# A change to a kernel

A Trainium2 kernel in Tile. Each change is traced through the code before it is run; then its result is given, and at the end why.

## The inputs

From the reference program:

~~~python
D_MODEL = 2048
BATCH = 1
SEQ = 256
DEPTH = 2
N_MIXERS = 2
N_POOL_LAYERS = (DEPTH + 1) // 2
N_ATTN_LAYERS = DEPTH // 2
EPS = 1e-6
POOL_WINDOWS = (2, 4, 8, 16)
N_POOL_GROUPS = 4
POOL_GROUP_DIM = D_MODEL // N_POOL_GROUPS
POOL_IN = 2 * D_MODEL
N_HEADS = 16
HEAD_DIM = D_MODEL // N_HEADS
ATTN_WIDTH = N_HEADS * HEAD_DIM
ROT_DIM = HEAD_DIM // 4
IDX_HEADS = 16
IDX_DIM = 64
IDX_ROT = IDX_DIM // 4
ROPE_THETA = 500000.0
TOP_K_MAX = 256
Q_BLOCK = 128
ATTN_SPLITS = (ATTN_WIDTH, 2 * ATTN_WIDTH, 3 * ATTN_WIDTH, 4 * ATTN_WIDTH,
               4 * ATTN_WIDTH + IDX_HEADS * IDX_DIM,
               4 * ATTN_WIDTH + IDX_HEADS * IDX_DIM + IDX_DIM)
ATTN_IN = 4 * ATTN_WIDTH + IDX_HEADS * IDX_DIM + IDX_DIM + IDX_HEADS
DEPTH_2 = 1
M_HEADS = 4
M_HEAD_DIM = 256
M_WIDTH = M_HEADS * M_HEAD_DIM
M_CHUNK = 128
CONV_WIDTH = 4
A_HEADS = 8
A_HEAD_DIM = 128
A_WIDTH = A_HEADS * A_HEAD_DIM
MOBA_BLOCK = 256
MOBA_TOPK = 3
ROPE_THETA_2 = 10000.0
D_FF = 4 * D_MODEL
def setup_inputs(seed=0):
    out = dict(first_inputs(seed))
    for name, value in second_inputs(seed + 1).items():
        if name != "x":
            out[name + "_2"] = value
    return out
def setup_inputs(seed=0):
    import zlib
    import numpy as np
    out = dict(_drawn_inputs(seed))
    spreads = {}
    factors = {'norm_g': 4.995, 'conv_b_2': 8.0, 'i_bias_2': 64.0}
    for name, (base, spread) in spreads.items():
        noise = np.random.default_rng([zlib.crc32(name.encode()), seed]).standard_normal(out[name].shape)
        drawn = base * np.exp(spread * noise) if base else spread * noise
        out[name] = __import__('jax').numpy.asarray(drawn.astype(out[name].dtype))
    for name, factor in factors.items():
        out[name] = (out[name] * factor).astype(out[name].dtype)
    return out
~~~

## The kernel

This version passes the check below. Parts that the changes do not touch are left out, as marked.

~~~python
from contextlib import ExitStack
from collections import deque
import numpy as np
import concourse.bass as bass
import concourse.tile as tile
from concourse import mybir
F32 = mybir.dt.float32
F32R = mybir.dt.float32r
I32 = mybir.dt.int32
AF = mybir.ActivationFunctionType
OP = mybir.AluOpType
AX = mybir.AxisListType
D = 2048
T = 256
EPS = 1e-6
BIG = 1.0e30
PIECE = 2048
NATIVE = (2, 5)
HALF = PIECE // 2
NBLK = 31
COLS = [("c", 16), ("ng0", 16), ("ng1", 16), ("mb0", 48), ("mb1", 48), ("ps", 16), ("fg", 16),
        ("pre", 16), ("cw", 64), ("cb", 16), ("mn", 8), ("post", 16), ("fpre", 16), ("fpost", 16)]
COFF = {}
_o = 0
for _n, _w in COLS:
    COFF[_n] = _o
    _o += _w
NCOLS = _o
KC = [("ident", 128), ("caus", 384), ("tri", 256), ("fix", 32), ("freq", 88)]
KOFF = {}
# ... lines 31 to 34 left out
NKC = _o
KO_A = [8192, 8704, 0, 2048, 4096, 512, 2560, 4608]
def shape_constants():
    k = np.zeros((128, NKC), np.float32)
    p = np.arange(128)[:, None]
    j = np.arange(128)[None, :]
    def put(name, a):
        k[:, KOFF[name]:KOFF[name] + a.shape[1]] = a
    put("ident", (p == j).astype(np.float32))
    caus = np.concatenate([j <= p, np.ones((128, 128), bool), j <= p], 1)
    put("caus", caus.astype(np.float32))
    put("tri", (p <= np.arange(T)[None, :]).astype(np.float32))
    fix = np.ones((128, 32), np.float32)
    o = 0
    for w in (2, 4, 8, 16):
        fix[:, o:o + w] = (np.float32(w) / np.arange(1, w + 1, dtype=np.float32))[None]
        o += w
    put("fix", fix)
    f = np.float32
    q = f(500000.0) ** (-np.arange(16, dtype=f) * f(2) / f(32))
    i = f(500000.0) ** (-np.arange(8, dtype=f) * f(2) / f(16))
    a = f(1) / (f(10000.0) ** (np.arange(0, 128, 2, dtype=f) / f(128)))
    put("freq", np.broadcast_to(np.concatenate([q, i, a]).astype(f), (128, 88)))
    return k
def plan():
    st = []
    def mod(l, part, nb):
        return [("mod", l, part, nb, q) for q in range(8)]
    def weave(main, extra, ratio):
        out, x, acc = [], deque(extra), 0.0
        for m in main:
            out.append(m)
            acc += ratio
            while x and acc >= 1.0:
                out.append(x.popleft())
                acc -= 1.0
        return out + list(x)
    m0 = [mod(0, 0, b) for b in range(4)]
    m1 = [mod(1, 0, b) for b in range(4)]
    g0 = mod(0, 2, 0) + mod(0, 2, 1)
    g1 = mod(1, 2, 0) + mod(1, 2, 1)
    pin = [[("pin", b, c) for c in range(8)] for b in range(4)]
    st += m0[0]
    for b in range(3):
        st += weave(pin[b], m0[b + 1], 1.5)
    st += weave(pin[3], g0[:7], 0.9)
    st += weave([("grp", g) for g in range(4)], g0[7:10], 0.8)
    pout = [("pout", c, kb) for c in range(8) for kb in range(2)]
    st += weave(pout, g0[10:] + m1[0], 0.8)
    ain = [[("ain", b, c) for c in range(8)] for b in range(4)]
    for b in range(3):
        st += weave(ain[b], m1[b + 1], 1.5)
    st += ain[3]
    st += [("akw",)]
    def A(kind, off):
        return [(kind, off, q) for q in range(4)]
    def B(kind, c0, n):
        return [(kind, c, kb) for c in range(c0, c0 + n) for kb in range(2)]
    r = B("agate", 0, 4)
    for g in (2, 3):
        r += A("aq", g) + A("ak", g) + A("av", g) + B("agate", 2 * g, 2)
    st += weave(r, g1, 0.5)
    st += [("aout", 0, 0), ("aout", 1, 0), ("aout", 0, 1), ("aout", 1, 1)]
    st += [("aout", c, kb) for c in range(2, 8) for kb in range(2)]
    st += B("mo", 0, 4) + B("mq", 0, 4) + B("mk", 0, 4)
    st += [("sif",)]
    st += A("mv", 0) + A("mv", 1)
    st += B("gm", 0, 8)
    st += [("bm", c, 0) for c in range(8)]
    for g in range(2):
        st += A("bq", g) + A("bk", g) + A("bv", g)
    st += B("ga", 0, 8)
    st += [("ba", c, 0) for c in range(8)]
    st += [("sout", c, kb) for c in range(8) for kb in range(2)]
    def up(b):
        return [("up", b, c, kb) for c in range(4) for kb in range(2)]
    def down(b):
        return [("down", b, c) for c in range(8)]
    u = up(0)
    st += [u[0], u[2], u[1], u[3]] + u[4:]
    for b in range(1, 8):
        st += up(b) + down(b - 1)
    st += down(7)
    return st
def where(s):
    k = s[0]
    if k == "mod":
        _, l, part, nb, q = s
        if part == 0:
            return ("mod_w", l), q * 2, 2, (D + nb * 512, nb * 512), 512
        return ("mod_w", l), q * 2, 2, (2 * D + nb * 1024, 2 * D + nb * 1024 + 512), 512
    if k == "pin":
        return ("pool_w_in", 0), s[1] * 4, 4, s[2] * 512, 512
    if k == "grp":
        return ("pool_w_grp", s[1]), 0, 4, 0, 512
    if k == "ain":
        return ("attn_w_in", 0), s[1] * 4, 4, KO_A[s[2]], 512
    A = {"aq": ("attn_w_in", 0), "ak": ("attn_w_in", 2048), "av": ("attn_w_in", 4096),
         "mv": ("w_in_2", 2048), "bq": ("w_in_2", 4104), "bk": ("w_in_2", 5128), "bv": ("w_in_2", 6152)}
    if k in A:
        w, o = A[k]
        return (w, 0), s[2] * 4, 4, o + s[1] * 512, 512
    B = {"pout": ("pool_w_out", 0), "agate": ("attn_w_in", 6144), "aout": ("attn_w_out", 0),
         "mq": ("w_in_2", 0), "mk": ("w_in_2", 1024), "mo": ("w_in_2", 3072),
         "gm": ("w_in_2", 7176), "ga": ("w_in_2", 9224), "bm": ("w_branch_m_2", 0),
         "ba": ("w_branch_a_2", 0), "sout": ("w_out_2", 0)}
    if k in B:
        w, o = B[k]
        return (w, 0), s[2] * 8, 8, o + s[1] * 256, 256
    if k == "up":
        return ("w_up_2", 0), s[3] * 8, 8, s[1] * 1024 + s[2] * 256, 256
    if k == "down":
        return ("w_down_2", 0), s[1] * 8, 8, s[2] * 256, 256
    return None
def block_kernel(ctx, tc, xT, ws, cols, kc, wkw, wif, bif, pos, pos2, yT, stop=None, probe=None, mark=None):
    nc = tc.nc
    V, S, G, TE = nc.vector, nc.scalar, nc.gpsimd, nc.tensor
    const = ctx.enter_context(tc.tile_pool(name="const", bufs=1))
    hlp = ctx.enter_context(tc.tile_pool(name="hl", bufs=5))
    blk = ctx.enter_context(tc.tile_pool(name="blk", bufs=NBLK))
    w2 = ctx.enter_context(tc.tile_pool(name="w2", bufs=7))
    sm = ctx.enter_context(tc.tile_pool(name="sm", bufs=6))
    pmm = ctx.enter_context(tc.tile_pool(name="pmm", bufs=2, space=bass.MemoryType.PSUM))
    psd = ctx.enter_context(tc.tile_pool(name="psd", bufs=4, space=bass.MemoryType.PSUM))
    ctx.enter_context(tc.manual_schedule())
    def b4(shape, dt=F32, name="b"):
        return blk.tile(shape, dt, tag="b", name=name)
    def t2(name="t2"):
        return w2.tile([128, 2, T], F32, tag="w", name=name)
    def ps1(name="ps"):
        return psd.tile([128, 512], F32, tag="s", name=name)
    kt_ = const.tile([128, NKC], F32, name="kconst")
    ct_ = const.tile([128, NCOLS], F32, name="cols")
    bif_t = const.tile([128, 8], F32, name="bif")
    pos_t = const.tile([128, 4], I32, name="pos")
    nc.sync.dma_start(out=ct_, in_=cols)
    X = []
    def load_x():
        for i in range(4):
            x_ = b4([128, 4, T], name="x")
            nc.sync.dma_start(out=x_, in_=xT[:, i])
            X.append(x_)
    S.dma_start(out=kt_, in_=kc)
    S.dma_start(out=bif_t, in_=bif)
    S.dma_start(out=pos_t[:, 0:2], in_=pos)
    S.dma_start(out=pos_t[:, 2:4], in_=pos2)
    def K(name, n=None):
        w = dict(KC)[name]
        return kt_[:, KOFF[name]:KOFF[name] + (n or w)]
    def col(name, i):
        o = COFF[name] + i
        return ct_[:, o:o + 1]
    def colr(name, i, n):
        o = COFF[name] + i
        return ct_[:, o:o + n]
    ident = K("ident")
    ones = K("caus")[:, 128:256]
    def o1(name):
        return sm.tile([128, T], F32, tag="o1", bufs=6, name=name)
    def s384(name):
        return sm.tile([128, 384], F32, tag="att", bufs=6, name=name)
    def xt(kt):
        return X[kt // 4][:, kt % 4]
    def xt2(c):
        return X[c // 2][:, (c % 2) * 2:(c % 2) * 2 + 2]
    steps = plan()
    if stop is not None:
        steps = steps[:stop(steps)]
    nsteps = len(steps)
    raw, hl = {}, {}
    ptr = {"dma": 0, "pre": 0, "ws": 0}
    LEAD = 5
    def is_mm(s):
        return s[0] != "mod"
    def native(s):
        return s[0] in ("pin", "ain") and s[2] in NATIVE
# ... lines 211 to 223 left out
    def split_half(j):
        n = {"akw": 640, "sif": 64}.get(steps[j // 2][0], HALF)
        h = hlp.tile([128, HALF], F32R, tag="h", name="wh")
        l = hlp.tile([128, HALF], F32R, tag="l", name="wl")
        r = raw.pop(j)[:, :n]
        S.activation(out=h[:, :n], in_=r, func=AF.Copy)
        V.tensor_tensor(out=l[:, :n], in0=r, in1=h[:, :n].bitcast(F32), op=OP.subtract)
        hl[j] = (h, l)
    def ahead(depth):
        while True:
# ... lines 234 to 251 left out
            if not moved:
                break
    def weights(i, nk, n):
        hv = [hl.pop(2 * i), hl.pop(2 * i + 1)]
        def get(k):
            a, k = divmod(k, nk // 2)
            return tuple(w[:, k * n:k * n + n] for w in hv[a])
        return get
    post = []
    def flush():
        for f in post:
            f()
        post.clear()
    def mmB(P, xs, W, nk, k0, first, last):
        for k in range(nk):
            x = xs(k0 + k)
            h, l = W(k)
            for j in range(2):
                w = slice(j * 128, j * 128 + 128)
                TE.matmul(out=P[:, j], lhsT=h[:, w], rhs=x.rearrange("p a t -> p (a t)"),
                          start=first and k == 0, stop=False, skip_group_check=True)
                TE.matmul(out=P[:, j, T:], lhsT=l[:, w], rhs=x[:, 0], start=False,
                          stop=last and k == nk - 1, skip_group_check=True)
        flush()
    def mmN(P, xs, W, k0):
        g = dict(skip_group_check=True)
        for k in range(4):
            x = xs(k0 + k)
            h, l = W(k)
            for j in range(4):
                w = slice(j * 128, j * 128 + 128)
                o = P[:, j // 2, (j % 2) * T:(j % 2) * T + T]
                TE.matmul(out=o, lhsT=h[:, w], rhs=x[:, 0], start=k == 0 and j % 2 == 0, stop=False, **g)
                TE.matmul(out=o, lhsT=h[:, w], rhs=x[:, 1], start=False, stop=False, **g)
                TE.matmul(out=o, lhsT=l[:, w], rhs=x[:, 0], start=False, stop=k == 3, **g)
        flush()
    def mmN1(P, r):
        for k in range(4):
            x = st["hf"][:, k]
            for j in range(4):
                w = (k % 2) * 512 + j * 128
                TE.matmul(out=P[:, j // 2, (j % 2) * T:(j % 2) * T + T], lhsT=r[k // 2][:, w:w + 128], rhs=x,
                          start=k == 0 and j % 2 == 0, stop=k == 3, skip_group_check=True)
        flush()
    def mmA1(P, r):
        for k in range(4):
            x = st["hf"][:, k]
            for t in range(2):
                TE.matmul(out=P[:, t], lhsT=x[:, t * 128:t * 128 + 128],
                          rhs=r[k // 2][:, (k % 2) * 512:(k % 2) * 512 + 512], start=k == 0, stop=k == 3)
        flush()
    def mmA(P, xs, W, nk, n, k0, first, last):
        for k in range(nk):
            x = xs(k0 + k)
            h, l = W(k)
            for t in range(2):
                ts = slice(t * 128, t * 128 + 128)
                o = P[:, t, :n]
                a, z = first and k == 0, last and k == nk - 1
                TE.matmul(out=o, lhsT=x[:, 0, ts], rhs=h, start=a, stop=False)
                TE.matmul(out=o, lhsT=x[:, 0, ts], rhs=l, start=False, stop=False)
                TE.matmul(out=o, lhsT=x[:, 1, ts], rhs=h, start=False, stop=z)
        flush()
    def pm():
        return pmm.tile([128, 2, 512], F32, tag="m", name="P")
    def ev(P):
        t = t2("half")
        S.activation(out=t, in_=P[:, :, T:], func=AF.Copy)
        return P[:, :, :T], t
    def evs(P, out):
        a, b = ev(P)
        V.tensor_tensor(out=out, in0=a, in1=b, op=OP.add)
    def split2(src, dst):
        S.activation(out=dst[:, :, 0], in_=src, func=AF.Copy)
        V.tensor_tensor(out=dst[:, :, 1], in0=src, in1=dst[:, :, 0].bitcast(F32), op=OP.subtract)
    def hlview(lst):
        return lambda kt: lst[kt // 2][:, kt % 2]
    class SumSq:
        def __init__(self, buf=None):
            self.acc, self.buf = None, buf
        def add(self, src):
            if self.acc is None:
                self.acc = b4([128, 2, T], name="ssq") if self.buf is None else self.buf
                S.activation(out=self.acc, in_=src, func=AF.Square)
            else:
                q = t2("sq")
                S.activation(out=q, in_=src, func=AF.Square)
                V.tensor_tensor(out=self.acc, in0=self.acc, in1=q, op=OP.add)
        def total(self):
            p = ps1("ssum")
            for t in range(2):
                for j in range(2):
                    TE.matmul(out=p[:, t:t + 1], lhsT=self.acc[:, j, t * 128:t * 128 + 128], rhs=ones[:, 0:1],
                              start=j == 0, stop=j == 1)
            return p[:, :2]
    def rsqrt(v, out):
        n = v.shape[-1]
        s = sm.tile([128, 8], F32, tag="rs", name="rs")
        a, b = s[:, 0:n], s[:, 4:4 + n]
        S.activation(out=a, in_=v, func=AF.Sqrt)
        V.reciprocal(out=out, in_=a)
        V.tensor_tensor(out=a, in0=out, in1=out, op=OP.mult)
        V.scalar_tensor_tensor(out=b, in0=a, scalar=-0.5, in1=v, op0=OP.mult, op1=OP.mult)
        V.scalar_tensor_tensor(out=out, in0=b, scalar=1.5, in1=out, op0=OP.add, op1=OP.mult)
    def small(n, name):
        return sm.tile([128, n], F32, tag=name, bufs=2, name=name)
    def rstd_col(total, name):
        v = small(2, "var")
        V.tensor_scalar(v, total, 1.0 / D, EPS, op0=OP.mult, op1=OP.add)
        r = small(2, name)
        rsqrt(v, r)
        return r
    def rows(c):
        p = ps1("rows")
        for t in range(2):
            TE.matmul(out=p[:, t * 128:t * 128 + 128], lhsT=c[:, t:t + 1].to_broadcast([128, 128]), rhs=ident,
                      start=True, stop=True)
        return p[:, :T]
    def rows_sb(c, name):
        r = const.tile([128, T], F32, tag="rstd", bufs=3, name=name)
        S.activation(out=r, in_=rows(c), func=AF.Copy)
        return r
    st = {}
    lanes = (deque(), deque())
    def advance():
        for q in lanes:
            while q:
                try:
                    next(q[0])
                    break
                except StopIteration:
                    q.popleft()
    def drain():
        while any(lanes):
            advance()
    cs = const.tile([128, 16], F32, name="cs")
    S.activation(out=cs, in_=colr("c", 0, 16), func=AF.Silu)
    def x_norm():
        p = ps1("ssum")
        for i in range(4):
            q = [t2("sq"), t2("sq")]
            for j in range(2):
                S.activation(out=q[j], in_=X[i][:, 2 * j:2 * j + 2], func=AF.Square)
            for j in range(4):
                for t in range(2):
                    TE.matmul(out=p[:, t:t + 1], lhsT=q[j // 2][:, j % 2, t * 128:t * 128 + 128],
                              rhs=ones[:, 0:1], start=i == 0 and j == 0 and t == 0,
                              stop=i == 3 and j == 3, skip_group_check=True)
        return rows_sb(rstd_col(p[:, :2], "rs0"), "rstd0")
    trig = const.tile([128, 2, 2, 88], F32, name="trig")
    def angles():
        pf = sm.tile([128, 4], F32, name="pf")
        V.tensor_copy(out=pf, in_=pos_t)
# ... lines 405 to 415 left out
        for bits in (3, 9, 15, 21):
            q = np.floor(rest * 2.0 ** bits) / 2.0 ** bits
            parts.append(q)
            rest -= q
        parts.append(rest)
        for q in parts:
            if q:
                V.scalar_tensor_tensor(out=a, in0=k, scalar=-float(q), in1=a, op0=OP.mult, op1=OP.add)
        V.tensor_scalar(a, a, float(np.float32(np.pi)), -float(np.float32(np.pi)), op0=OP.min, op1=OP.max)
        S.activation(out=trig[:, 1], in_=a, func=AF.Sin)
        S.activation(out=k, in_=a, func=AF.Sin, scale=0.5)
        V.tensor_tensor(out=k, in0=k, in1=k, op=OP.mult)
        V.tensor_scalar(trig[:, 0], k, -2.0, 1.0, op0=OP.mult, op1=OP.add)
    modc = const.tile([128, 2, 3, 16], F32, name="modc")
    mst = {}
    def mod_half(s, a, r):
        _, l, part, nb, q = s
        k = 2 * q + a
        if k < 2:
            mst[s[1:4] + (a,)] = b4([128, 1024], name="macc")
        acc = mst[s[1:4] + (a,)]
        if k < 2:
            V.tensor_scalar(acc, r, cs[:, k:k + 1], None, op0=OP.mult)
        else:
            V.scalar_tensor_tensor(out=acc, in0=r, scalar=cs[:, k:k + 1], in1=acc, op0=OP.mult, op1=OP.add)
    def mod_done(l, part, nb):
        p = ps1("modp")
        for a in range(2):
            acc = mst.pop((l, part, nb, a))
            for j in range(8):
                TE.matmul(out=p[:, j:j + 1], lhsT=acc[:, j * 128:(j + 1) * 128], rhs=ones[:, 0:1],
                          start=a == 0 and j == 0, stop=a == 1, skip_group_check=True)
        mb = "mb%d" % l
        if part == 2:
            V.tensor_tensor(out=modc[:, l, 2, nb * 8:nb * 8 + 8], in0=p[:, :8],
                            in1=colr(mb, 32 + nb * 8, 8), op=OP.add)
            return
        o = modc[:, l, 1, nb * 4:nb * 4 + 4]
        V.tensor_tensor(out=o, in0=p[:, :4], in1=colr(mb, 16 + nb * 4, 4), op=OP.add)
        V.scalar_tensor_tensor(out=o, in0=o, scalar=1.0, in1=colr("ng%d" % l, nb * 4, 4), op0=OP.add, op1=OP.mult)
        V.tensor_tensor(out=modc[:, l, 0, nb * 4:nb * 4 + 4], in0=p[:, 4:8], in1=colr(mb, nb * 4, 4), op=OP.add)
        make_h(l, nb)
    def make_h(l, nb):
        if nb == 0:
            st["h"] = []
        if NATIVE:
            st["hf"] = b4([128, 4, T], name="hf")
        for i in range(2):
            d = b4([128, 2, 2, T], F32R, name="hHL")
            st["h"].append(d)
            t = st["hf"][:, 2 * i:2 * i + 2] if NATIVE else t2("ht")
            for j in range(2):
                f = nb * 4 + i * 2 + j
                V.scalar_tensor_tensor(out=t[:, j], in0=xt(f), scalar=modc[:, l, 1, f:f + 1],
                                       in1=st["rstd"], op0=OP.mult, op1=OP.mult)
                S.activation(out=t[:, j], in_=t[:, j], func=AF.Identity, bias=modc[:, l, 0, f:f + 1])
            split2(t, d)
    def hx(kt):
        return st["h"][kt // 2][:, kt % 2]
    kacc = {}
    def k_acc(key, P, b):
        f = P.rearrange("p a n -> p (a n)")
        if b == 0:
            kacc[key] = b4([128, 1024], name="kacc")
            S.activation(out=kacc[key], in_=f, func=AF.Copy)
        else:
            V.tensor_tensor(out=kacc[key], in0=f, in1=kacc[key], op=OP.add)
    def pool_group(g):
        v = kacc.pop(("pin", g)).rearrange("p (a t) -> p a t", a=4)
        w = 2 << g
        cur, sh = v, 1
# ... lines 487 to 492 left out
        V.tensor_tensor(out=cur[:, :, :w], in0=cur[:, :, :w],
                        in1=kt_[:, None, o:o + w].to_broadcast([128, 4, w]), op=OP.mult)
        V.scalar_tensor_tensor(out=cur, in0=cur, scalar=1.0 / w, in1=v, op0=OP.mult, op1=OP.subtract)
# ... lines 496 to 516 left out
    def transpose_heads(src, dst):
        for i in range(2):
            transpose_two(src, dst, i)
    def transpose_two(src, dst, i):
        p = ps1("tp")
        for j in range(2):
            for t in range(2):
                TE.transpose(p[:, j * T + t * 128:j * T + t * 128 + 128],
                             src[:, t, (2 * i + j) * 128:(2 * i + j + 1) * 128], ident)
        S.activation(out=dst[:, 2 * i:2 * i + 2].rearrange("p a t -> p (a t)"), in_=p, func=AF.Copy)
    def attention(heads, madd, scale, done):
        n = len(heads)
        pr, pt = {}, {}
        def s_stage(i):
            q, k, _ = heads[i]()
            p = ps1("att")
            TE.matmul(out=p[:, :128], lhsT=q[:, :128], rhs=k[:, :128], start=True, stop=True)
            TE.matmul(out=p[:, 128:384], lhsT=q[:, 128:], rhs=k, start=True, stop=True)
            e = s384("prob")
            mx = sm.tile([128, 4], F32, tag="mx", name="mx")
            V.tensor_tensor(out=e, in0=p[:, :384], in1=madd(), op=OP.add)
            for j, c in enumerate((slice(0, 128), slice(128, 384))):
                V.tensor_reduce(out=mx[:, j:j + 1], in_=e[:, c], axis=AX.X, op=OP.max, negate=True)
            V.tensor_scalar(mx[:, 0:2], mx[:, 0:2], scale, None, op0=OP.mult)
            for j, c in enumerate((slice(0, 128), slice(128, 384))):
                S.activation(out=e[:, c], in_=e[:, c], func=AF.Exp, bias=mx[:, j:j + 1], scale=scale,
                             accum_out=mx[:, 2 + j:3 + j])
            V.reciprocal(out=mx[:, 2:4], in_=mx[:, 2:4])
            for j, c in enumerate((slice(0, 128), slice(128, 384))):
                V.tensor_scalar(e[:, c], e[:, c], mx[:, 2 + j:3 + j], None, op0=OP.mult)
            pr[i] = e
        def t_stage(i):
            e = pr.pop(i)
            p = ps1("att")
            TE.transpose(p[:, 0:128], e[:, 0:128], ident)
            TE.transpose(p[:, 128:256], e[:, 128:256], ident)
            TE.transpose(p[:, 256:384], e[:, 256:384], ident)
            o = s384("probT")
            S.activation(out=o, in_=p[:, :384], func=AF.Copy)
            pt[i] = o
        def v_stage(i):
            _, _, v = heads[i]()
            o = pt.pop(i)
            p = ps1("att")
            g = dict(skip_group_check=True)
            TE.matmul(out=p[:, 128:T], lhsT=v[:, 1], rhs=o[:, T:384], start=True, stop=False, **g)
            TE.matmul(out=p[:, :T], lhsT=v[:, 0], rhs=o[:, :T], start=False, stop=True, **g)
            done(i, p[:, :T])
        for i in range(n + 2):
            if i >= 2:
                v_stage(i - 2)
            if 1 <= i <= n:
                t_stage(i - 1)
            if i < n:
                s_stage(i)
            yield
    mask = const.tile([128, 384], F32, name="mask")
    def indexer():
# ... lines 575 to 577 left out
        V.tensor_copy(out=ki[:, :, :64], in_=kw[:, :, :64])
        rope(V, ki[:, :, :64], 1, 64, 8, 16)
        V.tensor_copy(out=ki[:, :, 64:], in_=ki[:, :, :64])
        wi = sm.tile([128, 2, 16], F32, tag="wi", bufs=1, name="wi")
# ... lines 582 to 589 left out
        S.activation(out=kiT, in_=p[:, :T], func=AF.Copy)
# ... lines 591 to 615 left out
        V.tensor_tensor(out=work, in0=sc, in1=mask, op=OP.add)
        m8 = sm.tile([128, 16], F32, tag="m8", bufs=1, name="m8")
# ... lines 618 to 624 left out
        V.scalar_tensor_tensor(out=mask, in0=work, scalar=-3.0e38, in1=K("caus"), op0=OP.is_equal, op1=OP.mult)
        V.tensor_scalar(mask, mask, -1.0, BIG, op0=OP.add, op1=OP.mult)
    def og_tile(i):
        while len(st["og"]) <= i // 2:
            st["og"].append(b4([128, 2, 2, T], F32R, name="ogHL"))
        return st["og"][i // 2]
    qT, kT, vt = {}, {}, {}
    def dsa_group(g):
        while "ready" not in st:
            yield
        rope(V, st["aq", g], 4, 128, 16, 0)
        rope(V, st["ak", g], 4, 128, 16, 0)
        yield
        for nm, dd in (("aq", qT), ("ak", kT)):
            dd[g] = b4([128, 4, T], name=nm + "T")
            transpose_heads(st.pop((nm, g)), dd[g])
            yield
    def dsa_attention(groups):
        def get(h):
            g = h // 4
            return lambda: (qT[g][:, h % 4], kT[g][:, h % 4], vt[g][:, :, (h % 4) * 128:(h % 4) * 128 + 128])
        def done(i, p):
            h = groups[0] * 4 + i
            t = o1("og")
            V.tensor_tensor(out=t, in0=p, in1=st["gate", h // 4][:, h % 4], op=OP.mult)
            d = og_tile(h)[:, h % 2]
            S.activation(out=d[:, 0], in_=t, func=AF.Copy)
            V.tensor_tensor(out=d[:, 1], in0=t, in1=d[:, 0].bitcast(F32), op=OP.subtract)
            if h % 4 == 3:
                for dd in (qT, kT, vt):
                    dd.pop(h // 4)
                st.pop(("gate", h // 4))
# ... lines 657 to 660 left out
    def mlstm_gates(P):
        z = sm.tile([128, 2, 8], F32, tag="gz", bufs=1, name="gz")
# ... lines 663 to 665 left out
        lf = sm.tile([128, 2, 4], F32, tag="lf", bufs=1, name="lf")
        e = sm.tile([128, 2, 4], F32, tag="lfe", bufs=1, name="lfe")
        f = z[:, :, 4:8]
        V.tensor_scalar(e, f, -1.0, None, op0=OP.mult)
        V.tensor_tensor(out=e, in0=e, in1=f, op=OP.min)
        S.activation(out=e, in_=e, func=AF.Exp)
        V.tensor_scalar(e, e, 1.0, None, op0=OP.add)
        S.activation(out=e, in_=e, func=AF.Ln)
        V.tensor_scalar(lf, f, 0.0, None, op0=OP.min)
        V.tensor_tensor(out=lf, in0=lf, in1=e, op=OP.subtract)
# ... lines 676 to 678 left out
    ucol = const.tile([128, 2, 4], F32, name="ucol")
    fcol = const.tile([128, 2, 4], F32, name="fcol")
    def mlstm_cumsum():
        yield
        z, lf = st["z"], st["lf"]
        p = ps1("cum")
        for t in range(2):
            for s in range(t + 1):
                TE.matmul(out=p[:, t * 4:t * 4 + 4], lhsT=diag if s == t else ones, rhs=lf[:, s],
                          start=s == 0, stop=s == t)
        V.tensor_copy(out=fcol, in_=p[:, :8].rearrange("p (a b) -> p a b", a=2))
        V.tensor_tensor(out=ucol, in0=z[:, :, 0:4], in1=fcol, op=OP.subtract)
# ... lines 691 to 703 left out
        S.activation(out=lg, in_=p[:, T:], func=AF.Copy)
        V.tensor_tensor(out=u, in0=lg, in1=p[:, :T], op=OP.subtract)
        V.tensor_tensor_scan(out=M, data0=u, data1=u, initial=0.0, op0=OP.max, op1=OP.max)
# ... lines 707 to 711 left out
        V.tensor_scalar(dm, dm, 0.0, None, op0=OP.min)
        S.activation(out=dm, in_=dm, func=AF.Exp)
# ... lines 714 to 720 left out
        V.tensor_tensor(out=lim, in0=pc[:, :2], in1=fcol[:, :, h], op=OP.add)
        S.activation(out=lim, in_=lim, func=AF.Exp, scale=-1.0)
# ... lines 723 to 731 left out
        V.scalar_tensor_tensor(out=dm, in0=p[:, :384], scalar=1.0 / 16.0, in1=dm, op0=OP.mult, op1=OP.mult)
# ... lines 733 to 743 left out
        TE.matmul(out=pd[:, 0:1], lhsT=dm[:, :128], rhs=ones[:, 0:1], start=True, stop=True)
        TE.matmul(out=pd[:, 1:2], lhsT=dm[:, 128:T], rhs=ones[:, 0:1], start=True, stop=False)
        TE.matmul(out=pd[:, 1:2], lhsT=dm[:, T:384], rhs=ones[:, 0:1], start=False, stop=True)
        num = t2("num")
        S.activation(out=num, in_=pn.rearrange("p (a t) -> p a t", a=2), func=AF.Copy)
        sq = t2("nsq")
        S.activation(out=sq, in_=num, func=AF.Square)
        da = small(2, "da")
        S.activation(out=da, in_=pd[:, :2], func=AF.Abs)
        V.tensor_tensor(out=da, in0=da, in1=lim, op=OP.max)
        V.reciprocal(out=da, in_=da)
# ... lines 755 to 761 left out
        V.tensor_tensor(out=vv, in0=da, in1=da, op=OP.mult)
        V.scalar_tensor_tensor(out=vv, in0=pq[:, :2], scalar=1.0 / 256.0, in1=vv, op0=OP.mult, op1=OP.mult)
        V.tensor_scalar(vv, vv, EPS, None, op0=OP.add)
        rv = small(2, "hr")
        rsqrt(vv, rv)
        V.tensor_tensor(out=da, in0=da, in1=rv, op=OP.mult)
# ... lines 768 to 771 left out
        V.tensor_tensor(out=num, in0=num, in1=fr[:, None].to_broadcast([128, 2, T]), op=OP.mult)
# ... lines 773 to 780 left out
    def moba_group(g):
        if g == 0:
            V.tensor_scalar(mask, K("caus"), -1.0, BIG, op0=OP.add, op1=OP.mult)
        rope(V, st["bq", g], 4, 128, 64, 24)
        rope(V, st["bk", g], 4, 128, 64, 24)
        yield
        for nm, dd in (("bq", qT), ("bk", kT)):
            dd[g] = b4([128, 4, T], name=nm + "T")
            transpose_heads(st.pop((nm, g)), dd[g])
            yield
    def moba_attention(g):
        def get(h):
            return lambda: (qT[g][:, h], kT[g][:, h], st["bv", g][:, :, h * 128:h * 128 + 128])
        def done(i, p):
            if i % 2 == 0:
                st["oa"].append(b4([128, 2, 2, T], F32R, name="oaHL"))
            d = st["oa"][-1][:, i % 2]
            S.activation(out=d[:, 0], in_=p, func=AF.Copy)
            V.tensor_tensor(out=d[:, 1], in0=p, in1=d[:, 0].bitcast(F32), op=OP.subtract)
            if i == 3:
                qT.pop(g), kT.pop(g), st.pop(("bv", g))
        while g not in kT:
            yield
        yield from attention([get(h) for h in range(4)], lambda: mask, 128.0 ** -0.5, done)
    def depth_of(s):
        return {"pin": 10, "ain": 7, "aq": 4, "ak": 4, "av": 4, "agate": 4}.get(s[0], 6)
    P = {}
    def actB(s, xs, W):
        kind, c, kb = s[0], s[-2], s[-1]
        key = s[:-1]
        if kb == 0:
            P[key] = pm()
        mmB(P[key], xs, W, 8, kb * 8, kb == 0, kb == 1)
        return P.pop(key) if kb == 1 else None
    def actA(s, W):
        key = s[:2]
        if s[2] == 0:
            P[key] = pm()
        mmA(P[key], hx, W, 4, 512, s[2] * 4, s[2] == 0, s[2] == 3)
        return P.pop(key) if s[2] == 3 else None
    def residual(P_, c, g):
        for half in range(2):
            for j in range(2):
                f = 2 * c + j
                V.scalar_tensor_tensor(out=xt(f), in0=P_[:, j, half * T:half * T + T], scalar=g(f),
                                       in1=xt(f), op0=OP.mult, op1=OP.add)
    def do(i, s):
        k = s[0]
        if k == "mod":
            if s[4] == 7:
                mod_done(*s[1:4])
            return
        if native(s):
            r = [raw.pop(2 * i), raw.pop(2 * i + 1)]
            p = pm()
            (mmN1 if k == "pin" else mmA1)(p, r)
        else:
            W = weights(i, *{"akw": (16, 80), "sif": (16, 8)}.get(k) or where(s)[2::2])
            p = None
        if k == "pin":
            _, b, c = s
            if p is None:
                p = pm()
                mmN(p, hx, W, 4 * b)
            post.append(lambda: k_acc(("pin", c), p, b))
            if b == 3:
                flush()
                if c == 0:
                    st["pl"] = []
                if c >= 4:
                    S.activation(out=kacc["pin", c], in_=kacc["pin", c], func=AF.Silu)
                if c == 7:
                    st.pop("h")
                if c in (0, 1, 4, 7):
                    pool_group((0, 1, 4, 7).index(c))
        elif k == "grp":
# ... lines 857 to 863 left out
            for i_ in range(2):
# ... lines 865 to 870 left out
                split2(t, d)
                st["g"].append(d)
            if g == 3:
                st.pop("pl")
        elif k == "pout":
            if s[1:] == (0, 0):
                st["ssq"] = SumSq()
                angles()
            p = actB(s, hlview(st["g"]), W)
            if p is not None:
                c = s[1]
                residual(p, c, lambda f: modc[:, 0, 2, f:f + 1])
                st["ssq"].add(xt2(c))
                if c == 7:
                    st.pop("g")
                    st["rstd"] = rows_sb(rstd_col(st["ssq"].total(), "rs1"), "rstd1")
        elif k == "ain":
            _, b, c = s
            if p is None:
                p = pm()
                mmA(p, hx, W, 4, 512, 4 * b, True, True)
            post.append(lambda: k_acc(("ain", c), p, b))
            if b == 3:
                flush()
                nm = ["qi0", "qi1", ("aq", 0), ("ak", 0), ("av", 0), ("aq", 1), ("ak", 1), ("av", 1)][c]
                t = kacc.pop(("ain", c)).rearrange("p (a n) -> p a n", a=2)
                if nm[0] == "av":
                    vt[nm[1]] = t
                else:
                    st[nm] = t
        elif k == "akw":
            p = pm()
            mmA(p, hx, W, 16, 80, 0, True, True)
            st["kw"] = sm.tile([128, 2, 80], F32, tag="kw", bufs=1, name="kw")
# ... lines 905 to 910 left out
        elif k in ("aq", "ak", "av"):
# ... lines 912 to 932 left out
        elif k == "aout":
            if s[1:] == (0, 1):
                drain()
            if s[1:] == (0, 0):
                sq = b4([128, 2, 2, T], name="ssq")
                st["ssq"], st["ssq2"] = SumSq(sq[:, 0]), SumSq(sq[:, 1])
                st["hcol"] = sm.tile([128, 16], F32, tag="hcol", bufs=1, name="hcol")
# ... lines 940 to 964 left out
        elif k in ("mq", "mk"):
# ... lines 966 to 977 left out
                    V.tensor_scalar(o[:, j], u[:, j], cw[3], col("cb", b0 + j), op0=OP.mult, op1=OP.add)
# ... lines 979 to 983 left out
        elif k in ("mo", "gm", "ga"):
# ... lines 985 to 988 left out
                def gate_out():
                    if c % 2 == 0:
                        st[nm, c // 2] = b4([128, 4, T], name=nm)
                    o = st[nm, c // 2][:, (c % 2) * 2:(c % 2) * 2 + 2]
                    evs(p, o)
                    V.tensor_tensor(out=o, in0=o, in1=st["r3"][:, None].to_broadcast([128, 2, T]), op=OP.mult)
                    S.activation(out=o, in_=o, func=AF.Sigmoid)
# ... lines 996 to 998 left out
        elif k in ("mv", "bq", "bk", "bv"):
# ... lines 1000 to 1015 left out
        elif k in ("bm", "ba"):
# ... lines 1017 to 1101 left out
        V.tensor_tensor(out=v, in0=rf, in1=rf, op=OP.mult)
        V.scalar_tensor_tensor(out=v, in0=tot2, scalar=1.0 / D, in1=v, op0=OP.mult, op1=OP.mult)
        V.tensor_scalar(v, v, EPS, None, op0=OP.add)
        r3 = small(2, "r3")
        rsqrt(v, r3)
        V.tensor_tensor(out=r3, in0=r3, in1=rf, op=OP.mult)
# ... lines 1108 to 1125 left out
                V.scalar_tensor_tensor(out=m[:, o + j], in0=m[:, o + j], scalar=col("post", f), in1=r,
                                       op0=OP.mult, op1=OP.mult)
# ... lines 1128 to 1133 left out
    def ffn_norm():
        r = rstd_col(st["ssq"].total(), "rffn")
        st["r2"] = small(2, "r2")
        V.tensor_tensor(out=st["r2"], in0=r, in1=r, op=OP.mult)
# ... lines 1138 to 1141 left out
        V.tensor_tensor(out=v, in0=r2, in1=r2, op=OP.mult)
        V.scalar_tensor_tensor(out=v, in0=tot, scalar=1.0 / D, in1=v, op0=OP.mult, op1=OP.mult)
        V.tensor_scalar(v, v, EPS, None, op0=OP.add)
        f = small(2, "ff")
        rsqrt(v, f)
        V.tensor_tensor(out=f, in0=f, in1=r2, op=OP.mult)
# ... lines 1148 to 1163 left out
    for i, s in enumerate(steps):
        if i > 7:
            ahead(depth_of(s))
        if mark is not None:
            mark(nc, i, s)
        do(i, s)
        if is_mm(s):
            advance()
    if probe is not None:
        probe(locals())
_OUTS = [((1, 256, 2048), "float32")]
def pack(inp):
    names = {"mod_w": 2, "pool_w_in": 1, "attn_w_in": 1, "attn_w_out": 1, "pool_w_out": 1, "w_in_2": 1,
             "w_branch_m_2": 1, "w_branch_a_2": 1, "w_out_2": 1, "w_up_2": 1, "w_down_2": 1}
    src = {n: np.asarray(inp[n]) for n in names}
    grp = np.asarray(inp["pool_w_grp"])[0]
    pl = [w for w in map(where, plan()) if w is not None]
    ws = np.empty((len(pl), 2, 128, HALF), np.float32)
    for i, ((n, l), k0, nk, c0, ncol) in enumerate(pl):
        w = grp[l] if n == "pool_w_grp" else src[n][l]
        c0 = c0 if isinstance(c0, tuple) else (c0,)
        nh = nk // 2
        o = ws[i].reshape(2, 128, nh, len(c0), ncol)
        for j, c in enumerate(c0):
            a = w[k0 * 128:(k0 + nk) * 128, c:c + ncol]
            o[:, :, :, j] = a.reshape(2, nh, 128, ncol).transpose(0, 2, 1, 3)
    def cv(a):
        return np.asarray(a).reshape(-1, 128).T
    g = {"c": inp["c"], "ng0": np.asarray(inp["norm_g"])[0], "ng1": np.asarray(inp["norm_g"])[1],
         "mb0": np.asarray(inp["mod_b"])[0], "mb1": np.asarray(inp["mod_b"])[1], "ps": inp["pool_scale"],
         "fg": inp["final_g"], "pre": inp["norm_mix_pre_2"], "cw": inp["conv_w_2"], "cb": inp["conv_b_2"],
         "mn": inp["mlstm_norm_2"], "post": inp["norm_mix_post_2"], "fpre": inp["norm_ffn_pre_2"],
         "fpost": inp["norm_ffn_post_2"]}
    cols = np.ascontiguousarray(np.concatenate([cv(g[n]) for n, _ in COLS], 1))
    def small(a):
        return np.ascontiguousarray(a.reshape(16, 128, -1).transpose(1, 0, 2).reshape(128, -1))
    wkw = small(src["attn_w_in"][0][:, 9216:9296])
    wif = small(src["w_in_2"][0][:, 4096:4104])
    bif = np.ascontiguousarray(np.broadcast_to(np.concatenate(
        [np.asarray(inp["i_bias_2"])[0], np.asarray(inp["f_bias_2"])[0]])[None], (128, 8)))
    xT = np.ascontiguousarray(np.asarray(inp["x"])[0].T.reshape(4, 4, 128, T).transpose(2, 0, 1, 3))
    pos = np.ascontiguousarray(np.asarray(inp["positions"])[0].reshape(2, 128).T)
    pos2 = np.ascontiguousarray(np.asarray(inp["positions_2"])[0].reshape(2, 128).T)
    return {"xT": xT, "ws": ws, "cols": cols, "kc": shape_constants(), "wkw": wkw, "wif": wif, "bif": bif,
            "pos": pos, "pos2": pos2}
def kernel(**inputs):
    import concourse.bacc as _bacc
    from concourse.bass_utils import run_bass_kernel_spmd as _run
    nc = _bacc.Bacc("TRN2", target_bir_lowering=False, num_devices=1)
    arrays, args = {}, {}
    for name, a in pack(inputs).items():
        arrays["in_" + name] = a
        args[name] = nc.dram_tensor("in_" + name, a.shape, mybir.dt.from_np(a.dtype), kind="ExternalInput").ap()
    args["yT"] = nc.dram_tensor("out_yT", (128, 4, 4, T), F32, kind="ExternalOutput").ap()
    with tile.TileContext(nc) as tc, ExitStack() as ctx:
        block_kernel(ctx, tc, **args)
    r = _run(nc, [arrays], core_ids=[0])
    y = r.results[0]["out_yT"]
    return np.ascontiguousarray(y.transpose(3, 1, 2, 0).reshape(1, T, D))
~~~

## The check

Each version is built for the chip and then run in the instruction-level simulator with its race detector on. The run must end, and the outputs must be finite and agree with the reference within bounds. A version can fail by a data race, a semaphore race, a deadlock, NaN or inf, wrong values, a read of memory that it has not written, or a refusal by the build. The simulator fills memory that was never written with NaN and refuses most reads of bytes that still belong to an earlier tile. Tile gives a tile its slot at its first write; tiles of one tag take their slots in the order in which the code first writes them, while other ready work may be reordered; a deadlock over slots is found when the kernel is built.

## Change 1, to the kernel above

~~~diff
--- before.py
+++ after.py
@@ -17,8 +17,8 @@
 PIECE = 2048
 NATIVE = (2, 5)
 HALF = PIECE // 2
-NBLK = 31
-COLS = [("c", 16), ("ng0", 16), ("ng1", 16), ("mb0", 48), ("mb1", 48), ("ps", 16), ("fg", 16),
+NBLK = 29
+COLS = [("ng0", 16), ("ng1", 16), ("mb0", 48), ("mb1", 48), ("ps", 16), ("fg", 16),
         ("pre", 16), ("cw", 64), ("cb", 16), ("mn", 8), ("post", 16), ("fpre", 16), ("fpost", 16)]
 COFF = {}
 _o = 0
@@ -58,8 +58,8 @@
     return k
 def plan():
     st = []
-    def mod(l, part, nb):
-        return [("mod", l, part, nb, q) for q in range(8)]
+    def mod(l, b):
+        return [("mod", l, part, 4 * b + j) for j in range(4) for part in (1, 0)]
     def weave(main, extra, ratio):
         out, x, acc = [], deque(extra), 0.0
         for m in main:
@@ -69,10 +69,10 @@
                 out.append(x.popleft())
                 acc -= 1.0
         return out + list(x)
-    m0 = [mod(0, 0, b) for b in range(4)]
-    m1 = [mod(1, 0, b) for b in range(4)]
-    g0 = mod(0, 2, 0) + mod(0, 2, 1)
-    g1 = mod(1, 2, 0) + mod(1, 2, 1)
+    m0 = [mod(0, b) for b in range(4)]
+    m1 = [mod(1, b) for b in range(4)]
+    g0 = [("mod", 0, 2, f) for f in range(16)]
+    g1 = [("mod", 1, 2, f) for f in range(16)]
     pin = [[("pin", b, c) for c in range(8)] for b in range(4)]
     st += m0[0]
     for b in range(3):
@@ -119,10 +119,7 @@
 def where(s):
     k = s[0]
     if k == "mod":
-        _, l, part, nb, q = s
-        if part == 0:
-            return ("mod_w", l), q * 2, 2, (D + nb * 512, nb * 512), 512
-        return ("mod_w", l), q * 2, 2, (2 * D + nb * 1024, 2 * D + nb * 1024 + 512), 512
+        return ("mod_w", s[1]), s[2], s[3]
     if k == "pin":
         return ("pool_w_in", 0), s[1] * 4, 4, s[2] * 512, 512
     if k == "grp":
@@ -146,7 +143,7 @@
     if k == "down":
         return ("w_down_2", 0), s[1] * 8, 8, s[2] * 256, 256
     return None
-def block_kernel(ctx, tc, xT, ws, cols, kc, wkw, wif, bif, pos, pos2, yT, stop=None, probe=None, mark=None):
+def block_kernel(ctx, tc, xT, ws, cb, cols, kc, wkw, wif, bif, pos, pos2, yT, stop=None, probe=None, mark=None):
     nc = tc.nc
     V, S, G, TE = nc.vector, nc.scalar, nc.gpsimd, nc.tensor
     const = ctx.enter_context(tc.tile_pool(name="const", bufs=1))
@@ -384,8 +381,9 @@
     def drain():
         while any(lanes):
             advance()
-    cs = const.tile([128, 16], F32, name="cs")
-    S.activation(out=cs, in_=colr("c", 0, 16), func=AF.Silu)
+    cs = const.tile([128, D], F32, name="cs")
+    nc.scalar.dma_start(out=cs, in_=cb)
+    S.activation(out=cs, in_=cs, func=AF.Silu)
     def x_norm():
         p = ps1("ssum")
         for i in range(4):
@@ -427,49 +425,34 @@
         V.tensor_tensor(out=k, in0=k, in1=k, op=OP.mult)
         V.tensor_scalar(trig[:, 0], k, -2.0, 1.0, op0=OP.mult, op1=OP.add)
     modc = const.tile([128, 2, 3, 16], F32, name="modc")
-    mst = {}
+    msum = const.tile([128, 2, 3, 16, 2], F32, name="msum")
     def mod_half(s, a, r):
-        _, l, part, nb, q = s
-        k = 2 * q + a
-        if k < 2:
-            mst[s[1:4] + (a,)] = b4([128, 1024], name="macc")
-        acc = mst[s[1:4] + (a,)]
-        if k < 2:
-            V.tensor_scalar(acc, r, cs[:, k:k + 1], None, op0=OP.mult)
-        else:
-            V.scalar_tensor_tensor(out=acc, in0=r, scalar=cs[:, k:k + 1], in1=acc, op0=OP.mult, op1=OP.add)
-    def mod_done(l, part, nb):
-        p = ps1("modp")
-        for a in range(2):
-            acc = mst.pop((l, part, nb, a))
-            for j in range(8):
-                TE.matmul(out=p[:, j:j + 1], lhsT=acc[:, j * 128:(j + 1) * 128], rhs=ones[:, 0:1],
-                          start=a == 0 and j == 0, stop=a == 1, skip_group_check=True)
-        mb = "mb%d" % l
-        if part == 2:
-            V.tensor_tensor(out=modc[:, l, 2, nb * 8:nb * 8 + 8], in0=p[:, :8],
-                            in1=colr(mb, 32 + nb * 8, 8), op=OP.add)
-            return
-        o = modc[:, l, 1, nb * 4:nb * 4 + 4]
-        V.tensor_tensor(out=o, in0=p[:, :4], in1=colr(mb, 16 + nb * 4, 4), op=OP.add)
-        V.scalar_tensor_tensor(out=o, in0=o, scalar=1.0, in1=colr("ng%d" % l, nb * 4, 4), op0=OP.add, op1=OP.mult)
-        V.tensor_tensor(out=modc[:, l, 0, nb * 4:nb * 4 + 4], in0=p[:, 4:8], in1=colr(mb, nb * 4, 4), op=OP.add)
-        make_h(l, nb)
-    def make_h(l, nb):
-        if nb == 0:
+        _, l, part, f = s
+        V.scalar_tensor_tensor(out=r, in0=r, scalar=1.0, in1=cs[:, a * HALF:a * HALF + HALF], op0=OP.mult,
+                               op1=OP.mult, accum_out=msum[:, l, part, f, a:a + 1])
+    def mod_cols(l, part, f, n):
+        o = modc[:, l, part, f:f + n]
+        q = msum[:, l, part, f:f + n]
+        V.tensor_tensor(out=o, in0=q[:, :, 0], in1=q[:, :, 1], op=OP.add)
+        V.tensor_tensor(out=o, in0=o, in1=colr("mb%d" % l, part * 16 + f, n), op=OP.add)
+        if part == 1:
+            V.scalar_tensor_tensor(out=o, in0=o, scalar=1.0, in1=colr("ng%d" % l, f, n), op0=OP.add, op1=OP.mult)
+    def make_h(l, f):
+        mod_cols(l, 1, f, 2)
+        mod_cols(l, 0, f, 2)
+        if f == 0:
             st["h"] = []
-        if NATIVE:
+        if NATIVE and f % 4 == 0:
             st["hf"] = b4([128, 4, T], name="hf")
-        for i in range(2):
-            d = b4([128, 2, 2, T], F32R, name="hHL")
-            st["h"].append(d)
-            t = st["hf"][:, 2 * i:2 * i + 2] if NATIVE else t2("ht")
-            for j in range(2):
-                f = nb * 4 + i * 2 + j
-                V.scalar_tensor_tensor(out=t[:, j], in0=xt(f), scalar=modc[:, l, 1, f:f + 1],
-                                       in1=st["rstd"], op0=OP.mult, op1=OP.mult)
-                S.activation(out=t[:, j], in_=t[:, j], func=AF.Identity, bias=modc[:, l, 0, f:f + 1])
-            split2(t, d)
+        d = b4([128, 2, 2, T], F32R, name="hHL")
+        st["h"].append(d)
+        t = st["hf"][:, f % 4:f % 4 + 2] if NATIVE else t2("ht")
+        for j in range(2):
+            V.scalar_tensor_tensor(out=t[:, j], in0=xt(f + j), scalar=modc[:, l, 1, f + j:f + j + 1],
+                                   in1=st["rstd"], op0=OP.mult, op1=OP.mult)
+        for j in range(2):
+            S.activation(out=t[:, j], in_=t[:, j], func=AF.Identity, bias=modc[:, l, 0, f + j:f + j + 1])
+        split2(t, d)
     def hx(kt):
         return st["h"][kt // 2][:, kt % 2]
     kacc = {}
@@ -803,7 +786,7 @@
             yield
         yield from attention([get(h) for h in range(4)], lambda: mask, 128.0 ** -0.5, done)
     def depth_of(s):
-        return {"pin": 10, "ain": 7, "aq": 4, "ak": 4, "av": 4, "agate": 4}.get(s[0], 6)
+        return {"pin": 9, "ain": 7, "aq": 4, "ak": 4, "av": 4, "agate": 4, "up": 4, "down": 4}.get(s[0], 6)
     P = {}
     def actB(s, xs, W):
         kind, c, kb = s[0], s[-2], s[-1]
@@ -827,8 +810,16 @@
     def do(i, s):
         k = s[0]
         if k == "mod":
-            if s[4] == 7:
-                mod_done(*s[1:4])
+            _, l, part, f = s
+            if part == 2:
+                post.append(lambda: mod_cols(l, 2, f, 1))
+            elif part == 0 and f % 2 == 1:
+                nxt = next((steps[j] for j in range(i + 1, nsteps) if is_mm(steps[j])), ("",))
+                if nxt[0] in ("pin", "ain") and nxt[1] == f // 4:
+                    flush()
+                    make_h(l, f - 1)
+                else:
+                    post.append(lambda: make_h(l, f - 1))
             return
         if native(s):
             r = [raw.pop(2 * i), raw.pop(2 * i + 1)]
@@ -1179,17 +1170,18 @@
     grp = np.asarray(inp["pool_w_grp"])[0]
     pl = [w for w in map(where, plan()) if w is not None]
     ws = np.empty((len(pl), 2, 128, HALF), np.float32)
-    for i, ((n, l), k0, nk, c0, ncol) in enumerate(pl):
+    for i, ((n, l), *at) in enumerate(pl):
         w = grp[l] if n == "pool_w_grp" else src[n][l]
-        c0 = c0 if isinstance(c0, tuple) else (c0,)
-        nh = nk // 2
-        o = ws[i].reshape(2, 128, nh, len(c0), ncol)
-        for j, c in enumerate(c0):
-            a = w[k0 * 128:(k0 + nk) * 128, c:c + ncol]
-            o[:, :, :, j] = a.reshape(2, nh, 128, ncol).transpose(0, 2, 1, 3)
+        if n == "mod_w":
+            c0 = at[0] * D + at[1] * 128
+            ws[i] = w[:, c0:c0 + 128].reshape(2, HALF, 128).transpose(0, 2, 1)
+            continue
+        k0, nk, c0, ncol = at
+        a = w[k0 * 128:(k0 + nk) * 128, c0:c0 + ncol]
+        ws[i].reshape(2, 128, nk // 2, ncol)[...] = a.reshape(2, nk // 2, 128, ncol).transpose(0, 2, 1, 3)
     def cv(a):
         return np.asarray(a).reshape(-1, 128).T
-    g = {"c": inp["c"], "ng0": np.asarray(inp["norm_g"])[0], "ng1": np.asarray(inp["norm_g"])[1],
+    g = {"ng0": np.asarray(inp["norm_g"])[0], "ng1": np.asarray(inp["norm_g"])[1],
          "mb0": np.asarray(inp["mod_b"])[0], "mb1": np.asarray(inp["mod_b"])[1], "ps": inp["pool_scale"],
          "fg": inp["final_g"], "pre": inp["norm_mix_pre_2"], "cw": inp["conv_w_2"], "cb": inp["conv_b_2"],
          "mn": inp["mlstm_norm_2"], "post": inp["norm_mix_post_2"], "fpre": inp["norm_ffn_pre_2"],
@@ -1204,7 +1196,8 @@
     xT = np.ascontiguousarray(np.asarray(inp["x"])[0].T.reshape(4, 4, 128, T).transpose(2, 0, 1, 3))
     pos = np.ascontiguousarray(np.asarray(inp["positions"])[0].reshape(2, 128).T)
     pos2 = np.ascontiguousarray(np.asarray(inp["positions_2"])[0].reshape(2, 128).T)
-    return {"xT": xT, "ws": ws, "cols": cols, "kc": shape_constants(), "wkw": wkw, "wif": wif, "bif": bif,
+    cb = np.ascontiguousarray(np.broadcast_to(np.asarray(inp["c"]), (128, D)))
+    return {"xT": xT, "ws": ws, "cb": cb, "cols": cols, "kc": shape_constants(), "wkw": wkw, "wif": wif, "bif": bif,
             "pos": pos, "pos2": pos2}
 def kernel(**inputs):
     import concourse.bacc as _bacc
~~~

### Trace

1. The diff, in order.
- `NBLK` goes 31 to 29 (pool `blk`, tag `b`, 4096 B slots), and `COLS` loses `c`.
- `mod` now yields single-column steps `("mod", l, part, f)`. `m0`, `m1`, `g0` and `g1` are rebuilt.
- `where` gives a 3-tuple for mod.
- `block_kernel` gains `cb`.
- `cs` becomes [128, 2048], filled by DMA and then Silu.
- `mst`, the `macc` tiles and the `modp` PSUM matmuls go. `msum` [128,2,3,16,2] and an `accum_out` product in place over `r` arrive.
- `mod_done` becomes `mod_cols`, and `make_h(l, f)` handles two k-tiles per call, with `st["hf"]` allocated at `f % 4 == 0`.
- `depth_of` changes for pin, up and down.
- `do` calls `make_h` at once or through `post`.
- `pack` lays mod weights out transposed and adds `cb`.

2. Step counts. `mod(0, b)` gives 4 × 2 = 8 steps, as 8 values of `q` did. `g0` has 16, as 8 + 8 did. The slices `g0[:7]`, `g0[7:10]`, `g0[10:]` still cover all 16. Each step still has two 1024-wide halves.

3. Is the mod weight layout right? `w[:, c0:c0 + 128]` is (2048, 128). `reshape(2, HALF, 128).transpose(0, 2, 1)` gives (2, 128, 1024), the shape of `ws[i]`. Partition p of half a holds column c0+p over k = a*1024 to a*1024+1023, and it meets `cs[:, a * HALF:a * HALF + HALF]`. The column start is `part * D + f * 128`. The old code took scale from `D + nb*512`, shift from `nb*512` and gate from `2 * D`, so parts 1, 0, 2 agree. Bias offsets `part * 16 + f` match the old 16, 0 and 32.

4. Other packing: for non-mod pieces `c0` was always a scalar, so the old loop over `len(c0)` was one pass. The new reshape to (2, 128, nk//2, ncol) is the same array.

5. `cs`: `cb` is c broadcast on 128 rows. The DMA writes `cs`, then the Silu rewrites it in place, and Tile derives both waits from the accesses. The argument `cb` and the column name "cb" are a variable and a string key, so they do not meet. Silu was already used by the kernel.

6. Is the product legal? Output, both tensor inputs and `accum_out` are fp32 in SBUF, one Vector instruction, all starting at partition 0. The Trainium skill's VectorE page describes an accumulator output as a second part of the instruction; nothing printed shows the builder's argument check for this op. `msum[..., a:a + 1]` is written once per (l, part, f, a), and `mod_cols` sums the two. No accumulation across instructions is assumed.

7. Space: `blk` falls by 8192 B, `cs` grows by 8192 - 64 = 8128 B, `msum` adds 768 B and `cols` falls by 64 B. The net is +640 B per partition. Known parts: `hl` 40960, `blk` 118784, `w2` 14336, `o1` plus `att` 15360, and `const` about 20288, together 209728 B. The usable amount on the Trainium skill's SBUF page is about 208 KiB. Small `sm` tags take a share of the remaining about 3,100 B. Some `sm` tiles lie in left-out lines, so the total cannot be closed.

8. Slots: two `macc` tiles per running mod block vanish and `NBLK` drops by two. `ahead` and `issue` are left out, so the peak of tag `b` cannot be counted here. The order in `ahead` also stays open.

9. First trips of `do`. Steps 0 to 7 are mod(0, 0): (1,0), (0,0), (1,1), (0,1), (1,2), (0,2), (1,3), (0,3) as (part, f). At i=3, f=1: the next matmul step is ("pin", 0, 0) and `nxt[1] == f // 4` is 0 == 0, so `make_h(0, 0)` runs at once, allocating `hf` and writing `hf[:, 0:2]`. At i=7, f=3 writes `hf[:, 2:4]`. All four k-tiles exist before pin (0,0). The sums for steps 0-7 and `rstd` had to exist before the loop in the old version too, as `ahead` only starts at i=8.

10. Middle trips: `weave(pin[0], m0[1], 1.5)`. By hand:
- after c=0, acc 1.5, mod 0 is placed, leaving 0.5;
- after c=1, acc 2.0, mods 1 and 2;
- after c=2, acc 1.5, mod 3;
- after c=3, acc 2.0, mods 4 and 5;
- after c=4, acc 1.5, mod 6;
- after c=5, acc 2.0, mod 7.
Mod 3 is (part 0, f=5) and mod 7 is (part 0, f=7).

11. What does mod 3 do? The next matmul step is ("pin", 0, 3), and `nxt[1]` is 0 while `f // 4` is 1. So `post.append(lambda: make_h(l, f - 1))` is taken. Each `do` call has its own `l` and `f`, so the late binding is harmless. The `flush()` ending the `mmN` of pin (0,3) runs `make_h(0, 4)`, where `f % 4 == 0` holds, so `st["hf"] = b4(...)` rebinds the only name for the fp32 block. Only `hf[:, 0:2]` of the new tile is written, with k-tiles 4 and 5.

12. Does anyone still need the old `hf`? `NATIVE = (2, 5)`, so pin (0,5) is native. It comes after pin (0,3) and before mod 7. `mmN1` runs `x = st["hf"][:, k]` for k = 0..3. At that call `st["hf"]` is the new tile. For k=0,1 it reads k-tiles 4 and 5 against weights of rows 0-255, which is already wrong. For k=2,3 it reads bytes 2048 to 4095 per partition of a tile whose second half has no writer yet.

13. Could the second half be written earlier? Its writer is `make_h(0, 6)`, created only when `do` reaches mod 7, which lies after pin (0,5), and run in the flush of pin (0,6). In program order the matmuls come first, so Tile has no earlier write to wait on; it sees a later write after the read. The bytes are either never written or left from the slot's previous tile. In the old code `make_h` for the block ran only at `q == 7`, after c=5, so both native pieces still saw the old `hf`.

14. Split operands: `st["h"]` is a growing list indexed by k-tile, so `hx` stays right for the non-native pins. Only `hf`, a single name, breaks. The same weave serves `ain`, so ain (0,5) in `mmA1` repeats the fault for layer 1.

15. Weighing: the unwritten half of `hf` at pin (0,5) follows from printed lines on every schedule. Wrong values would come with it but later than the refused read. The open space sum and slot peak could stop the build first, yet no line shows it. The forecast is a read of memory that was never written or that still holds another tile's data.

Verdict before the run: it reads memory that it has not written, or goes out of bounds (chance of passing: 4 in 100).

### Result

The version read memory that it had not written, or went out of bounds.

~~~text
RuntimeError: Attempt to read data for sbuf tensor hf_539 (id: 109) accessed memory that's potentially conflicting with
  - raw_301 (line 158, 
~~~

## Trying a fix

Steps 11 to 13 found it. The message names `hf_539` (id: 109), consistent with the rebound `hf`; its unwritten bytes conflict with `raw_301`, to which line 158 belongs before the text is cut. The repair must bind and fill each block's `hf` only after c=5, in both layers.

~~~diff
--- before.py
+++ after.py
@@ -814,10 +814,12 @@
             if part == 2:
                 post.append(lambda: mod_cols(l, 2, f, 1))
-            elif part == 0 and f % 2 == 1:
+            elif part == 0 and f % 4 == 3:
                 nxt = next((steps[j] for j in range(i + 1, nsteps) if is_mm(steps[j])), ("",))
                 if nxt[0] in ("pin", "ain") and nxt[1] == f // 4:
                     flush()
+                    make_h(l, f - 3)
                     make_h(l, f - 1)
                 else:
+                    post.append(lambda: make_h(l, f - 3))
                     post.append(lambda: make_h(l, f - 1))
             return
~~~

Both halves of a block now follow its eighth mod, after c=5, so `hf` is whole at every native read. This also cures a hidden slip: `make_h(1, 0)` ran in the flush of pout (6,1), before `rstd1` existed; it now follows the last pout. Only one `hf` is live at a time, so the slot peak should not grow. The left-out lines of `ahead` and the values of the accumulated product remain the risk. Chance of passing: 85 in 100.

The patched version passed the check.

The pass bears out that rebinding `hf` inside a block was the fault, and the patch cures it; it was not run on a chip. "must bind and fill each block's `hf` only after c=5" is too strong: block 0's is filled before any pin, and a tile held per block would mend `hf` too, if tag `b` has a slot for a second one. The patch gives up preparing half a block early. No run tested the `rstd1` mend alone.

## Why change 1 failed

The deciding rule is the check's: most reads of bytes that still belong to an earlier tile are refused, and this matmul's read was. Before the change, `make_h(l, nb)` ran once per block, from the step with `q == 7`, so both native pieces of the current block came first, and in layer 1 so did the last pout. A chip would be harmed too, by the code alone: k-tiles 4 and 5 would meet the weights of rows 0 to 255, and old bytes the rest.

The trace in hindsight. The forecast was right. Steps 10 to 13 decided it, and their weave counts recount correctly.

Step 14 is false: "Only `hf`, a single name, breaks". In `weave(pout, g0[10:] + m1[0], 0.8)` the layer 1 step (part 0, f=1) is the tenth extra, placed after pout (6,0), so the early call also took the wrong `st["rstd"]`. The trace missed that second fault. The patched version removes it together with the first, so the runs do not tell whether its wrong values would exceed the bounds.

Step 9 rests on left-out lines for the sums and `rstd`. The first result settles the doubts of steps 7, 8 and 15 about a build refusal, and step 13's alternative: the bytes belonged to `raw_301`.

To carry over. When a producer of a shared tile is split into smaller calls, list every consumer scheduled between the first call and the last. Check which tile the shared name is bound to at each, and which per-phase values such as `st["rstd"]` the early calls now read.
